# A change to a kernel

A Trainium2 kernel in raw Bass. Each change is traced through the code before it is run; then its result is given, and at the end why.

## The inputs

From the reference program:

~~~python
D_MODEL = 1024
BATCH = 1
SEQ = 1024
DEPTH = 2
GRID_W = 64
CTX_LEN = 256
EPS = 1e-6
F_GROUPS = 4
F_GDIM = 64
F_WIDTH = F_GROUPS * F_GDIM
NA_HEADS = 8
HEAD_DIM = 64
NA_WIDTH = NA_HEADS * HEAD_DIM
NA_WIN_R = 8
NA_WIN_C = 16
ATTN_SCALE = HEAD_DIM ** -0.5
ROPE_BASE = 10000.0
ROPE_HALF = HEAD_DIM // 2
ROPE_PER_AXIS = HEAD_DIM // 4
CONV_WIDTH = 256
CONV_K = 3
N_BRANCH = 3
COL_F = 0
COL_Q = COL_F + F_WIDTH
COL_K = COL_Q + NA_WIDTH
COL_V = COL_K + NA_WIDTH
COL_CX = COL_V + NA_WIDTH
COL_CB = COL_CX + CONV_WIDTH
COL_CC = COL_CB + CONV_WIDTH
COL_G = COL_CC + CONV_WIDTH
IN_WIDTH = COL_G + N_BRANCH * D_MODEL
N_EXPERTS = 16
N_GROUPS = 4
EXPERTS_PER_GROUP = N_EXPERTS // N_GROUPS
TOPK_GROUPS = 1
TOP_K = 2
D_EXPERT = 512
MOE_BLOCK = 128
kernel_name = 'hybrid_fourier_na_conv_grouped_moe_dit'
_drawn_inputs = setup_inputs
def setup_inputs(seed: int = 0) -> dict:
    key = jax.random.key(seed)
    ks = jax.random.split(key, 24)
    D = D_MODEL
    def nrm(k, shape, scale):
        return jax.random.normal(k, shape, jnp.float32) * scale
    return {
        'x': nrm(ks[0], (BATCH, SEQ, D), 1.0),
        'c': nrm(ks[1], (BATCH, D), 1.0),
        'ctx': nrm(ks[2], (BATCH, CTX_LEN, D), 1.0),
        'c_ctx': nrm(ks[3], (D,), 1.0),
        'ada_w': nrm(ks[4], (DEPTH, D, 6 * D), 0.5 * D ** -0.5),
        'ada_b': nrm(ks[5], (DEPTH, 6 * D), 0.02),
        'norm1_g': 1.0 + nrm(ks[6], (DEPTH, D), 0.05),
        'w_in': nrm(ks[7], (DEPTH, D, IN_WIDTH), D ** -0.5),
        'qn_g': 1.0 + nrm(ks[8], (DEPTH, HEAD_DIM), 0.05),
        'kn_g': 1.0 + nrm(ks[9], (DEPTH, HEAD_DIM), 0.05),
        'rpb': nrm(ks[10], (DEPTH, NA_HEADS, 2 * NA_WIN_R - 1, 2 * NA_WIN_C - 1), 0.2),
        'conv_w': nrm(ks[11], (DEPTH, CONV_K, CONV_WIDTH), CONV_K ** -0.5),
        'w_f': nrm(ks[12], (DEPTH, F_WIDTH, D), F_WIDTH ** -0.5),
        'w_na': nrm(ks[13], (DEPTH, NA_WIDTH, D), NA_WIDTH ** -0.5),
        'w_cv': nrm(ks[14], (DEPTH, CONV_WIDTH, D), CONV_WIDTH ** -0.5),
        'w_o': nrm(ks[15], (DEPTH, D, D), D ** -0.5),
        'norm2_g': 1.0 + nrm(ks[16], (DEPTH, D), 0.05),
        'router_w': nrm(ks[17], (D, N_EXPERTS), D ** -0.5),
        'router_b': nrm(ks[18], (N_EXPERTS,), 0.01),
        'w1': nrm(ks[19], (DEPTH, N_EXPERTS, D, D_EXPERT), D ** -0.5),
        'w3': nrm(ks[20], (DEPTH, N_EXPERTS, D, D_EXPERT), D ** -0.5),
        'w2': nrm(ks[21], (DEPTH, N_EXPERTS, D_EXPERT, D), D_EXPERT ** -0.5),
    }
def setup_inputs(seed=0):
    import zlib
    import numpy as np
    out = dict(_drawn_inputs(seed))
    spreads = {}
    factors = {'qn_g': 5.909, 'kn_g': 5.512, 'rpb': 6.499}
    for name, (base, spread) in spreads.items():
        noise = np.random.default_rng([zlib.crc32(name.encode()), seed]).standard_normal(out[name].shape)
        drawn = base * np.exp(spread * noise) if base else spread * noise
        out[name] = __import__('jax').numpy.asarray(drawn.astype(out[name].dtype))
    for name, factor in factors.items():
        out[name] = (out[name] * factor).astype(out[name].dtype)
    return out
~~~

## The kernel

This version passes the check below. Parts that the changes do not touch are left out, as marked.

~~~python
import concourse.bass as bass
from concourse import mybir
from contextlib import ExitStack
import numpy as np
F32 = mybir.dt.float32
F32R = mybir.dt.float32r
I32 = mybir.dt.int32
ALU = mybir.AluOpType
ACT = mybir.ActivationFunctionType
AX = mybir.AxisListType
P = 128
D = 1024
DEPTH = 2
SEQ = 1024
# ... lines 15 to 18 left out
KD = D // P
NTX = SEQ // P
NT = (SEQ + CTX) // P
TOK = SEQ + CTX
# ... lines 23 to 31 left out
BLOCK_R, BLOCK_C = 8, 16
# ... lines 33 to 37 left out
KS = (0, 256, 768, 1280, 1792, 2560)
# ... lines 39 to 43 left out
V_ADAB = V_C + 2 * KD
V_N1 = V_ADAB + DEPTH * 48
# ... lines 46 to 48 left out
V_TOTAL = V_RB + EXP
# ... lines 50 to 57 left out
A_X = 0
A_H = A_X + NT * D
A_ATT = A_H + NT * D
# ... lines 61 to 68 left out
    def __init__(self, sem, base=0):
        self.sem, self.base, self.n = sem, base, 0
    def up(self, instruction, by=1):
# ... lines 72 to 76 left out
def hybrid_backbone(nc, a, out):
    with ExitStack() as es:
# ... lines 79 to 81 left out
        banks = [w[:, 512 * i:512 * i + 512] for w in wide for i in range(2)]
# ... lines 83 to 85 left out
        vec = sb("vec", [P, V_TOTAL])
        mod = sb("mod", [P, DEPTH, 48, 2])
        scale1 = sb("scale1", [P, KD, 2])
# ... lines 89 to 92 left out
        squares = sb("squares", [P, NT])
        state = dict(
# ... lines 95 to 99 left out
            q_rows=nc.dram_tensor("q_rows", [TOK, NAW], F32).ap(),
            k_rows=nc.dram_tensor("k_rows", [TOK, NAW], F32).ap(),
            x_rows=nc.dram_tensor("x_rows", [TOK, D], F32).ap(),
# ... lines 103 to 111 left out
        def sem(name):
            n = names["used"]
            names["used"] += 1
            assert n < STAGE_SEMS
            return stage_semaphores.enter_context(
                nc.semaphore(f"{name}_{names['stage']}", num=sets[names["stage"] % 2][n]))
# ... lines 118 to 130 left out
        def place(at, *dims, dtype=F32):
            skip = at % 8
            start, n = at - skip, int(np.prod(dims)) + skip
            assert start + n <= ARENA
            if (start, n, dtype) not in placed:
                kind = "part" if dtype == F32R else "place"
                placed[start, n, dtype] = nc.alloc_sbuf_tensor_at(f"{kind}_{start}_{n}", [P, n], dtype,
                                                                  offset=arena_base + 4 * start)
            return shaped(placed[start, n, dtype][:, skip:n], dims)
        def part(at, *dims):
            return place(at, *dims, dtype=F32R)
        state["part"] = part
        state["sem"], state["place"], state["clear_last"] = sem, place, clear_last
# ... lines 144 to 157 left out
PLAN_USED = 96
# ... lines 159 to 176 left out
def apart(eng, passed):
    eng.sem_inc(passed, 1)
class Modulations:
    CH = 12
    def __init__(self, s, first, count, weights, rows, order=None):
        self.s, self.weights, self.rows = s, weights, rows
        self.chunks = order or range(first, first + count)
        sem = s["sem"]
# ... lines 185 to 188 left out
        layer, chunk = divmod(self.chunks[i], self.CH)
# ... lines 190 to 193 left out
    def clear_rows(self, dve):
        dve.memset(self.rows, 0.0).then_inc(self.copied, 1)
# ... lines 196 to 206 left out
    def copy(self, dve, i):
# ... lines 208 to 210 left out
        for j in range(4):
            dve.tensor_copy(self.rows[32 * j:32 * j + 2], self.s["banks"][6][32 * j:32 * j + 2, :])\
                .then_inc(self.copied, 1)
    def turn(self, pe, i):
# ... lines 215 to 217 left out
        for t in range(4):
            mm = pe.matmul(self.s["banks"][7][:, 2 * t:2 * t + 2], self.rows[:, t * P:(t + 1) * P],
                           self.s["select"][:], start=True, stop=True)
        mm.then_inc(self.turned, 1)
    def keep(self, dve, i):
        layer, chunk = divmod(self.chunks[i], self.CH)
        dve.wait_ge(self.turned, i + 1)
        at = V_ADAB + layer * 48 + 4 * chunk
        dve.tensor_tensor(self.s["mod"][:, layer, 4 * chunk:4 * chunk + 4, :],
                          self.s["banks"][7][:, 0:8].rearrange("p (t w) -> p t w", w=2),
                          self.s["vec"][:, at:at + 4].unsqueeze(2).broadcast_to([P, 4, 2]), ALU.add)\
            .then_inc(self.kept, 1)
# ... lines 230 to 235 stand in the diff
def arrive_and_project(s, layer, last):
    nc, sem, place, part, vec, mod, banks = (s[k] for k in ("nc", "sem", "place", "part", "vec", "mod", "banks"))
    HI, LO, U = part(A_H, NT, KD, P), part(A_X, NT, KD, P), place(A_U, NT, F_WIDTH)
    X, XN = place(A_H, NT, D), place(A_X, NT, D)
    F, Q, K, V = range(4)
    width = [256, 512, 512, 512]
    raw_at, hi_at = w_rows_at()
    at = A_ATT
    raw = [place(raw_at[c], KD, width[c]) for c in range(4)]
    wlo = [part(raw_at[c], KD, width[c]) for c in range(4)]
    whi = [part(hi_at[c], KD, width[c]) for c in range(4)]
    split_at = {F: 0, V: KD, Q: 2 * KD, K: 3 * KD} if layer == 0 else {Q: 0, K: KD}
    trig = place(at, 2, NTX, HD)
# ... lines 249 to 256 stand in the diff
    rot = [place(at + 2048 + i * 512, 512) for i in range(2)]
    at = A_ATT + 26624
# ... lines 259 to 262 left out
    ssum = place(at, 2, HEADS)
    hroot = place(at + 16, 2, HEADS)
# ... lines 265 to 283 stand in the diff
    s_trig, s_tab, s_mm, s_free, s_vc = sem("trig_loaded"), sem("tables"), sem("row_product"), sem("f_rows"), \
        sem("v_rows")
# ... lines 286 to 292 stand in the diff
        weights = [place(a, KD, 512) for a in (raw_at[Q], hi_at[Q], hi_at[V], A_X + 4 * D)]
        s_ada = [sem(f"ada_w_loaded_{i}") for i in range(FIRST_CHUNKS)]
# ... lines 295 to 304 left out
    with nc.Block() as block:
        @block.sync
        def _(sp):
            s["clear_last"](sp)
            if layer == 0:
                def load_x(t):
                    rows = s["a"]["x"][0][t * P:(t + 1) * P] if t < NTX else \
                        s["a"]["ctx"][0][(t - NTX) * P:(t - NTX + 1) * P]
                    sp.dma_start(X[:, t], rows).then_inc(s_x[t], 16)
                def load_ada(i):
                    sp.dma_start(weights[i], s["a"]["ada_w"][0, (2, 3, 0, 1)[i]]).then_inc(s_ada[i], 16)
                sp.dma_start(vec[:], s["a"]["vectors"]).then_inc(s_vec, 16)
# ... lines 317 to 326 left out
                    if t == 6:
                        sp.dma_start(trig, s["a"]["trig"]).then_inc(s_trig, 16)
# ... lines 329 to 336 stand in the diff
                for t in range(NT):
# ... lines 338 to 343 stand in the diff
                if layer and t < NT:
                    sp.wait_ge(s_up, t + 1)
                    sp.dma_start(s["x_rows"][t * P:(t + 1) * P], X[:, t]).then_inc(s_xst[t % 4], 16)
# ... lines 347 to 351 left out
            for m, (c, t) in enumerate(second):
                if (c, t) == (K, 1):
                    sp.wait_ge(s_mm, N1 + m - 1)
                    for i in range(4):
                        rows = slice(i % 2 * 4, i % 2 * 4 + 4)
                        sp.dma_start(conv_weights(s)[:, i // 2, rows], s["a"]["w_conv"][layer, :, i // 2, rows])\
                            .then_inc(s_ahead, 16)
                sp.wait_ge(s_res, m + 1)
                sp.dma_start(s["q_rows" if c == Q else "k_rows"][t * P:(t + 1) * P], res[(NT + m) % 4])\
# ... lines 361 to 366 left out
            sp.wait_ge(s_ahead, 64)
        @block.tensor
# ... lines 369 to 382 stand in the diff
                    for j in range(4):
                        mm = pe.transpose(banks[4 + 2 * (t % 2) + h][:, j * P:(j + 1) * P],
                                          XN[:, t, (4 * h + j) * P:(4 * h + j + 1) * P], s["ident"][:])
                    mm.then_inc(s_turn, 1)
            def product(n):
                c, t = work[n]
                m = n - N1
                if m < 0:
# ... lines 391 to 397 left out
                    if c == F or last and t >= NTX:
                        pe.wait_ge(s_lo, 2 * t + 2)
                else:
# ... lines 401 to 403 left out
                    elif m == 4:
                        pe.wait_ge(s_free, NF)
                        pe.wait_ge(s_vc, NT)
                    elif m >= 8:
# ... lines 408 to 423 left out
            def pick_rows(n):
# ... lines 425 to 430 left out
                pe.matmul(banks[n % 4][:], pick[:, 2 * v + w], partial[:, i], start=True, stop=True).then_inc(s_b, 1)
            if layer == 0:
# ... lines 433 to 442 left out
                for n in range(5, NR):
                    pick_rows(n)
            if layer:
                for n in range(NR):
# ... lines 447 to 457 left out
        def _(act):
            def round_weights(c, k):
                if k == 0:
                    act.wait_ge(s_w[c], 16)
                act.activation(whi[c][:, k], raw[c][:, k], ACT.Copy).then_inc(s_whi, 1)
# ... lines 463 to 469 stand in the diff
                    act.wait_ge(s_up, t + 1)
                    to = XN[:, t]
                else:
                    act.wait_ge(s_x[t], 16)
                    if t:
                        act.wait_ge(s_x2, t)
                    to = junk
                act.activation(to, X[:, t], ACT.Square, accum_out=sq[:, t:t + 1]).then_inc(s_x2, 1)
                act.wait_ge(s_x2, t + 1)
                act.activation(root[:, t:t + 1], sq[:, t:t + 1], ACT.Sqrt, bias=s["eps"][:, 0:1], scale=1.0 / D)\
                    .then_inc(s_xroot, 1)
            def copy_turned(t):
                if layer:
                    act.wait_ge(s_xst[t % 4], 16 * (t // 4 + 1))
                for h in range(2):
                    act.wait_ge(s_turn, 2 * t + h + 1)
                    act.activation(HI[:, t, 4 * h:4 * h + 4].rearrange("p a b -> p (a b)"),
                                   banks[4 + 2 * (t % 2) + h][:], ACT.Copy).then_inc(s_hi, 1)
            def copy_f(t):
                n = place_of[F, t]
                act.wait_ge(s_mm, n + 1)
                act.activation(U[:, t], banks[n % 4][:, 0:256], ACT.Copy).then_inc(s_free, 1)
            def copy_v(t):
# ... lines 493 to 496 left out
                act.activation(res[t % 4], banks[n % 4][:], ACT.Copy).then_inc(s_vc, 1)
            if layer == 0:
                def copy_partials(i):
                    act.wait_ge(s_prod, i + 1)
                    for j in (2, 3):
                        act.activation(partial[32 * j:32 * j + 2, i], banks[4 + i][32 * j:32 * j + 2, :], ACT.Copy)\
# ... lines 503 to 514 left out
                act.activation(s["silu"][:], vec[:, V_C:V_C + 2 * KD].rearrange("p (k w) -> p k w", w=2),
# ... lines 516 to 519 left out
                measure(0)
# ... lines 521 to 524 left out
                for k in range(KD):
                    round_weights(F, k)
                copy_rows(6)
# ... lines 528 to 536 stand in the diff
                copy_turned(t)
                if layer == 0 and t == 0:
                    for k in range(KD):
                        round_weights(V, k)
                if layer and t == 0:
                    measure(1)
                if t + 2 < NT:
                    measure(t + 2)
                if t == NT - 1:
                    for k in range(KD):
                        round_weights(Q, k)
                if t:
                    copy_v(t - 1)
            if not last:
                copy_f(NT - 1)
            copy_v(NT - 1)
            for m, (c, t) in enumerate(second):
                if c == Q and t < KD:
# ... lines 555 to 563 left out
        def _(dve):
            def leave_weights(c, k):
                dve.wait_ge(s_whi, split_at[c] + k + 1)
                dve.tensor_tensor(wlo[c][:, k], raw[c][:, k], whi[c][:, k].bitcast(F32), ALU.subtract)\
                    .then_inc(s_wlo, 1)
            def update(t):
                dve.wait_ge(s_y[t % 5], 16 * (t // 5 + 1))
                if t == 0:
                    wait_rows(dve, 2, 1)
                dve.tensor_tensor(XN[:, t], XN[:, t], g2[t // NTX], ALU.mult).then_inc(s_gy, 1)
                if t >= NTX:
                    dve.wait_ge(s_x[t], 16)
                dve.wait_ge(s_gy, t + 1)
                dve.tensor_tensor(X[:, t], X[:, t], XN[:, t], ALU.add).then_inc(s_up, 1)
            def scale(t):
                w = t // NTX
# ... lines 580 to 583 left out
                dve.scalar_tensor_tensor(XN[:, t], X[:, t], rstd[:, t:t + 1], gain[w], ALU.mult, ALU.mult)\
                    .then_inc(s_a, 1)
            def norm(t):
                w = t // NTX
# ... lines 588 to 590 left out
                dve.tensor_tensor(XN[:, t], XN[:, t], shift[w], ALU.add).then_inc(s_xn, 1)
            def leave_turned(t):
                for h in range(2):
                    dve.wait_ge(s_hi, 2 * t + h + 1)
                    at = slice(4 * h, 4 * h + 4)
                    if h == 0:
                        dve.wait_ge(s_turn, 2 * t + 2)
# ... lines 598 to 609 stand in the diff
                    for j in (0, 1):
                        dve.tensor_copy(partial[32 * j:32 * j + 2, i], banks[4 + i][32 * j:32 * j + 2, :])\
                            .then_inc(s_part, 1)
# ... lines 613 to 620 left out
                for n in range(4):
                    _, w, h = rows[n]
                    dve.wait_ge(s_b, n + 1)
                    cs = slice(h * 512, (h + 1) * 512)
                    dve.tensor_tensor(gain[w][:, cs], banks[n][:], gain1[:, cs], ALU.mult).then_inc(s_gain, 1)
# ... lines 626 to 628 left out
                dve.wait_ge(s_a, 1)
                wait_rows(dve, 1, 0)
                dve.tensor_tensor(XN[:, 0], XN[:, 0], shift[0], ALU.add).then_inc(s_xn, 1)
# ... lines 632 to 638 stand in the diff
            for t in range(NT):
                if layer and 0 < t < NT - 2:
                    update(t + 2)
# ... lines 642 to 650 left out
            for k in range(KD):
                leave_weights(Q, k)
            RQ = V_QG + layer * 4 * HD
            dve.wait_ge(s_trig, 16)
            dve.tensor_scalar(gq, vec[:, RQ:RQ + HD], HD ** -0.5, None, ALU.mult).then_inc(s_tab, 1)
            for j in range(4):
                g = vec[:, RQ + j * HD:RQ + (j + 1) * HD].unsqueeze(1).broadcast_to([P, NTX, HD])
                if j < 2:
                    dve.tensor_scalar(tabs[:, j], trig[:, j % 2], HD ** -0.5, None, ALU.mult).then_inc(s_tab, 1)
                    dve.wait_ge(s_tab, 2 + 2 * j)
                    dve.tensor_tensor(tabs[:, j], tabs[:, j], g, ALU.mult).then_inc(s_tab, 1)
                else:
                    dve.tensor_tensor(tabs[:, j], trig[:, j % 2], g, ALU.mult).then_inc(s_tab, 1)
            dve.wait_ge(s_tab, 7)
            for m, (c, t) in enumerate(second):
                b = m % 2
                if c == Q and t < KD:
# ... lines 668 to 671 left out
                dve.tensor_reduce(ssum[:, b], sqb[b].rearrange("p (h d) -> p h d", d=HD), AX.X,
                                  ALU.add).then_inc(s_ss, 1)
# ... lines 674 to 678 left out
                dve.tensor_tensor(xr[b].rearrange("p (h d) -> p h d", d=HD),
                                  banks[(4 + m) % 8][:].rearrange("p (h d) -> p h d", d=HD),
                                  rinv[:, b].unsqueeze(2).broadcast_to([P, HEADS, HD]), ALU.mult).then_inc(s_xr, 1)
                dve.wait_ge(s_xr, m + 1)
                if t < NTX:
# ... lines 684 to 686 left out
                    for f in range(2):
                        dve.tensor_tensor(o[:, :, f], v[:, :, 1 - f],
                                          sn[:, f * 32:(f + 1) * 32].unsqueeze(1).broadcast_to([P, HEADS, 32]),
                                          ALU.mult).then_inc(s_rot, 1)
        @block.gpsimd
        def _(pool):
# ... lines 693 to 695 left out
            for m, (c, t) in enumerate(second):
# ... lines 697 to 708 left out
                if t < NTX:
                    rots += 2
                    pool.wait_ge(s_rot, rots)
                    pool.tensor_tensor(res[r], res[r], rot[b], ALU.add).then_inc(s_res, 1)
                else:
                    pool.sem_inc(s_res, 1)
# ... lines 715 to 718 left out
def conv_branch(s, layer, last):
    nc, sem, place, vec, banks = s["nc"], s["sem"], s["place"], s["vec"], s["banks"]
    part = s["part"]
# ... lines 722 to 725 left out
    at = A_ATT + 4096 + 512
# ... lines 727 to 740 left out
    s_x, s_g, s_u, s_y = sem("conv_x"), sem("conv_gate"), sem("conv_u"), sem("conv_y")
    NW = len(spans)
    with nc.Block() as block:
# ... lines 744 to 775 left out
        def _(act):
            for j in range(2):
                for k in range(KD):
                    act.activation(whi[:, j, k], wb[:, j, k], ACT.Copy).then_inc(s_whi, 1)
            for n, (j, (t0, tn, _)) in enumerate(work):
# ... lines 781 to 783 left out
                act.activation(xc[n % 2][:, 0:tn], banks[3 * (n % 2)][:, 0:tn], ACT.Copy).then_inc(s_x, 1)
                act.wait_ge(s_mm, 3 * n + 2)
                act.activation(YC[:, j, t0:t0 + tn], banks[3 * (n % 2) + 1][:, 0:tn], ACT.Copy).then_inc(s_g, 1)
            act.wait_ge(s_g, len(work))
        @block.vector
        def _(dve):
# ... lines 790 to 800 left out
            for n, (j, (t0, tn, off)) in enumerate(work):
                for q in range(3):
                    if q == 2:
                        dve.wait_ge(s_x, n + 1)
# ... lines 805 to 807 left out
                        dve.tensor_tensor(u[:, off + t0:off + t0 + tn], banks[3 * (n % 2) + 2][:, 0:tn],
                                          xc[n % 2][:, 0:tn], ALU.mult).then_inc(s_u, 1)
# ... lines 810 to 834 left out
def fourier_branch(s, layer, last):
    nc, sem, place, banks = s["nc"], s["sem"], s["place"], s["banks"]
    U, FT = place(A_U, NT, F_WIDTH), place(A_FT, 2, TOK)
    H = SEQ // 2
    at = A_R
# ... lines 840 to 847 left out
    at = A_R + 16384
# ... lines 849 to 857 left out
    with nc.Block() as block:
# ... lines 859 to 923 left out
        def _(act):
            for i in range(4):
                act.wait_ge(s_mm, i + 1)
                act.activation(ab[:, i, :], banks[i][:, 0:H], ACT.Copy).then_inc(s_ab, 1)
            for ct in range(2):
                act.wait_ge(s_mm, 5 + ct)
                act.activation(mid[:, ct:ct + 1], banks[ct][:, 0:1], ACT.Copy).then_inc(s_ab, 1)
            for ct in range(2):
                act.wait_ge(s_fm, ct + 1)
                act.activation(odd[ct], banks[5][:, 0:H], ACT.Copy).then_inc(s_odd, 1)
            if not last:
                for i in range(4):
                    act.wait_ge(s_mm, 7 + i)
                    act.activation(ab[:, i, 0:CTX], banks[i][:, 0:CTX], ACT.Copy).then_inc(s_ab, 1)
                act.wait_ge(s_ab, 10)
        @block.vector
        def _(dve):
# ... lines 941 to 949 left out
            for ct in range(2):
                dve.wait_ge(s_fm, ct + 1)
                dve.wait_ge(s_odd, ct + 1)
                dve.tensor_tensor(FT[:, ct, 0:H], banks[4][:, 0:H], odd[ct], ALU.add).then_inc(s_f, 1)
# ... lines 954 to 957 left out
            dve.tensor_copy(FT[:, :, H:H + 1], banks[4][:, 0:2].unsqueeze(2)).then_inc(s_f, 1)
# ... lines 959 to 964 left out
            dve.wait_ge(s_f, 5 if last else 7)
# ... lines 966 to 968 left out
    place = s["place"]
    qs, ks = place(A_QK, NT, P), place(A_QK + TOK, NT, P)
    return qs, ks, [place(A_QK + 2 * TOK + i * BIAS_SLOT, BIAS_SLOT) for i in range(3)]
def load_queries_and_keys(s, sp, pair, last, q_loaded, k_loaded):
# ... lines 973 to 975 left out
    for rb in range(2):
        rows = s["q_rows"][rb * 512:(rb + 1) * 512, cols].rearrange("(r b c) d -> b r c d", r=BLOCK_R, b=4)
# ... lines 978 to 986 left out
def attention(s, layer, last):
    nc, sem, place, banks, wide, ident = s["nc"], s["sem"], s["place"], s["banks"], s["wide"], s["ident"]
    ATT = place(A_ATT, PAIRS, TOK)
    at = A_R
# ... lines 991 to 1000 left out
    at = A_QK + 2 * TOK + 3 * BIAS_SLOT
# ... lines 1002 to 1023 left out
    s_sc, s_bi, s_nm = sem("scores"), sem("biased"), sem("neg_max")
# ... lines 1025 to 1298 left out
    at, n = q * KD + sum(BRANCH_KS[:q]), KD + BRANCH_KS[q]
    sp.dma_start(s["place"](GATE_W_AT[q], n, P), s["a"]["w_gates"][layer, bass.ds(chunk, 1), :, at:at + n]
                 .rearrange("o p k n -> p (o k) n")).then_inc(loaded, 16)
def gates_and_merge(s, layer, last):
    nc, sem, place, banks, part = s["nc"], s["sem"], s["place"], s["banks"], s["part"]
# ... lines 1304 to 1307 left out
    at = A_R + KD * TOK
# ... lines 1309 to 1330 left out
    with nc.Block() as block:
# ... lines 1332 to 1350 left out
        def _(pe):
            pe.sem_inc(s_bm, U)
            with pe.Fori(0, KD - 1, 2) as i:
                for b in range(2):
                    for n, (q, span) in enumerate(work):
                        t0, tn = spans[span]
                        src, ks = branches[q]
# ... lines 1358 to 1425 left out
def broadcast_columns(s, pe, columns, bank):
    for j, col in enumerate(columns):
        mm = pe.matmul(bank[:, j * P:(j + 1) * P], col.broadcast_to([P, P]), s["ident"][:], start=True, stop=True)
    return mm
def mix_and_route(s, layer, last):
    nc, sem, place, vec, mod, banks, part = (s[k] for k in ("nc", "sem", "place", "vec", "mod", "banks", "part"))
# ... lines 1432 to 1434 left out
    at = A_R + KD * TOK
# ... lines 1436 to 1439 left out
    X, H2 = [place(i * D, D) for i in range(3)], [place((3 + i) * D, D) for i in range(3)]
    mul, add = place(6 * D, 2, D), place(8 * D, 2, D)
    HT2 = [place(A_H + t * D, KD, P) for t in range(NQ)]
    junk = [place(A_H + t * D, D) for t in range(NQ)]
    at = A_R + KD * TOK + 8192
# ... lines 1445 to 1455 left out
        at, size = free[0], int(np.prod(dims))
        free[0] += (size + 7) // 8 * 8
        return place(at, *dims)
    S, M, OH = ([cell(*dims) for _ in range(2)] for dims in ((2, EXP), (2, EXP), (2, 2 * EXP)))
    MS = [cell(EXP) for _ in range(2)]
    SB, T1, T2 = cell(2, EXP), cell(2, EXP), cell(2, 2 * EXP)
    hi, both, top, mark = cell(8, 2), cell(8, 2), cell(8), cell(8)
    one, wd, fd = cell(2), cell(2, 2), cell(2, 2)
    sq, root, rstd = cell(NT), cell(NT), cell(NT)
    sc2 = cell(KD, 2)
    nb, acc, nbr, cmp, cols, before = cell(8), cell(EXP), cell(EXP), cell(EXP), cell(8), cell(EXP)
# ... lines 1467 to 1472 left out
    s_b, s_bc, s_sh, s_mul, s_one = sem("mod_rows"), sem("mod_rows_copied"), sem("scale2"), sem("scale2_gain"), \
        sem("ones")
    s_mm, s_t, s_x = sem("out_product"), sem("gated_out"), sem("x_updated")
# ... lines 1476 to 1485 left out
    CM, CB = 4 * KD, 3 * KD
# ... lines 1487 to 1490 left out
    with nc.Block() as block:
        @block.sync
        def _(sp):
            s["clear_last"](sp)
            def load_x(t):
                rows = s["x_rows"][t * P:(t + 1) * P]
                if layer == 0:
                    rows = s["a"]["x"][0][t * P:(t + 1) * P] if t < NTX else \
# ... lines 1499 to 1501 left out
            for i in range(2):
                rows = slice(4 * i, 4 * i + 4)
                sp.dma_start(wo[1][:, rows], s["a"]["w_o"][layer, 1, :, rows]).then_inc(s_w[i], 16)
# ... lines 1505 to 1511 left out
            for t in range(NQ):
                sp.wait_ge(s_x, updated(t))
                sp.dma_start(s["x_rows"][t * P:(t + 1) * P], X[t % 3]).then_inc(s_xst[t % 3], 16)
# ... lines 1515 to 1527 left out
        def _(pe):
            def broadcast(n):
# ... lines 1530 to 1532 left out
                if n >= 4:
                    pe.wait_ge(s_bc, n - 3)
                src = (mod[:, layer, 2 * KD:3 * KD, :], sc2, mod[:, layer, CB:CB + KD, :])[v]
                broadcast_columns(s, pe, [src[:, 4 * h + j, w:w + 1] for j in range(4)], banks[4 + n % 4])\
                    .then_inc(s_b, 1)
# ... lines 1538 to 1549 left out
            def turn(t):
                pe.wait_ge(s_h2, t + 1)
                if t == 0:
                    pe.wait_ge(s_bc, len(broadcasts))
# ... lines 1554 to 1615 left out
        def _(act):
            def round_weights(h, k):
                if h and k % 4 == 0:
                    act.wait_ge(s_w[k // 4], 16)
                act.activation(whi[h][:, k], wo[h][:, k], ACT.Copy).then_inc(s_whi, 1)
            def round_merged(t):
                act.activation(MHI[:, t], MERGED[:, :, t * P:(t + 1) * P], ACT.Copy).then_inc(s_mhi, 1)
# ... lines 1623 to 1633 left out
            def norm(t):
                act.wait_ge(s_x, updated(t))
                act.activation(junk[t], X[t % 3], ACT.Square, accum_out=sq[:, t:t + 1]).then_inc(s_sq, 1)
# ... lines 1637 to 1639 left out
            def copy_rows(n):
                v, w, h = broadcasts[n]
                act.wait_ge(s_b, n + 1)
                act.activation((g1, mul, add)[v][:, w, h * 512:(h + 1) * 512], banks[4 + n % 4][:], ACT.Copy)\
                    .then_inc(s_bc, 1)
# ... lines 1645 to 1664 left out
        def _(dve):
# ... lines 1666 to 1673 left out
            def update(t, h):
                n, cs = order(t, h), slice(h * 512, (h + 1) * 512)
                dve.wait_ge(s_mm, n + 1)
                if n >= 2:
                    dve.wait_ge(s_x, n - 1)
                dve.tensor_tensor(tmp[n % 2], banks[n % 4][:], g1[:, t // NTX, cs], ALU.mult).then_inc(s_t, 1)
# ... lines 1680 to 1682 left out
                dve.tensor_tensor(X[t % 3][:, cs], X[t % 3][:, cs], tmp[n % 2], ALU.add).then_inc(s_x, 1)
            def norm(t):
# ... lines 1685 to 1694 left out
                dve.tensor_tensor(H2[t % 3], H2[t % 3], add[:, w], ALU.add).then_inc(s_h2, 1)
            def choose(p):
# ... lines 1697 to 1725 left out
                dve.tensor_tensor(M[p % 2].rearrange("p t e -> p (t e)"), to[:, 0], to[:, 1], ALU.add).then_inc(s_m, 1)
# ... lines 1727 to 1732 left out
                dve.tensor_tensor(infof[:, 2 * p:2 * p + 2, :, 1].rearrange("p t j -> p j t"), wd,
                                  fd[:, 1].unsqueeze(1).broadcast_to([P, 2, 2]), ALU.mult).then_inc(s_wt, 1)
# ... lines 1735 to 1739 left out
                dve.tensor_tensor(MS[p % 2], MS[p % 2], M[p % 2][:, 1], ALU.add).then_inc(s_ms, 1)
            def locate(p):
                dve.wait_ge(s_pp, p + 1)
                dve.tensor_tensor(SB, banks[7][:, 0:2 * EXP].rearrange("p (t e) -> p t e", e=EXP),
                                  start.unsqueeze(1).broadcast_to([P, 2, EXP]), ALU.add).then_inc(s_rk, 1)
# ... lines 1745 to 1751 left out
            dve.tensor_scalar(sc2, mod[:, layer, CM:CM + KD, :], 1.0, None, ALU.add).then_inc(s_sh, 1)
# ... lines 1753 to 1757 left out
            dve.wait_ge(s_bc, 2 * NW)
# ... lines 1759 to 1761 left out
            for w in range(NW):
                dve.wait_ge(s_bc, 2 * NW + 2 * w + 2)
                dve.tensor_tensor(mul[:, w], mul[:, w], n2, ALU.mult).then_inc(s_mul, 1)
            dve.wait_ge(s_bc, 6 * NW)
# ... lines 1766 to 1785 left out
            dve.tensor_reduce(nb[0:EXP, 0:1], SB[0:EXP, 0, 0:NT], AX.X, ALU.add).then_inc(s_nb, 1)
# ... lines 1787 to 1800 left out
            do(dve.tensor_scalar(before, acc, acc[:, EXP - 1:EXP], 2.0, ALU.is_equal, ALU.mult))
            do(dve.tensor_tensor(before, before, acc, ALU.add))
# ... lines 1803 to 1810 left out
        def _(pool):
# ... lines 1812 to 1825 left out
            for i in range(2, NQ + 3):
                if i + 1 < NQ:
                    leave_merged(i + 1)
                if i % 2 == 0 and i >= 4:
                    send(i - 4)
# ... lines 1831 to 1837 stand in the diff
    wlo, whi = part(A_W13, 2, 2 * KD, DE), part(A_W13 + 16384, 2, 2 * KD, DE)
    w2 = place(A_W13 + 32768, 2, DE // P, D)
    at = 0
    xb = [place(at + i * D, D) for i in range(2)]
    at += 2 * D
    xhi, xlo = [part(at + i * D, KD, P) for i in range(2)], [part(at + (2 + i) * D, KD, P) for i in range(2)]
    xraw = [place(at + (2 + i) * D, KD, P) for i in range(2)]
    at += 4 * D
    yb = [place(at + i * D, D) for i in range(2)]
    at += 2 * D
# ... lines 1848 to 1853 left out
    s_w2 = [sem("w2_loaded_even"), sem("w2_loaded_odd")]
    s_whi, s_split = sem("w13_hi"), sem("w13_split")
# ... lines 1856 to 1861 stand in the diff
    weight = [t[:].bitcast(F32)[:, 1:2] for t in toadd]
    s_tx, s_xh, s_xl, s_h1, s_h3, s_sl, s_g = sem("slots_turned"), sem("slots_hi"), sem("slots_lo"), \
        sem("w1_product"), sem("w3_product"), sem("silu"), sem("gated")
    s_tg, s_gc, s_3c, s_done = sem("gated_turned"), sem("gated_copied"), sem("w3_product_copied"), sem("stores_done")
    s_y, s_yc, s_sp = sem("w2_product"), sem("y_copied"), sem("loads_passed")
    s_pass, s_yz = sem("gathers_passed"), sem("y_zeroed")
    def rounds(eng, body):
        used = eng.value_load(plan[0:1, PLAN_USED:PLAN_USED + 1], min_val=1, max_val=MAXB)
        with eng.Fori(0, ROUNDS) as r:
            with eng.If(used > r * 2):
                body(r)
        return used
    def block_start(eng, n):
        return eng.value_load(plan[0:1, bass.ds(n + PLAN_START, 1)], min_val=0, max_val=EXP * CAP // P) * P
    with nc.Block() as block:
        @block.sync
        def _(sp):
            s["clear_last"](sp)
            for b in range(2):
                sp.sem_inc(s_w2[b], 16)
            for e in range(EXP):
# ... lines 1883 to 1885 left out
                for i in range(PIECES):
                    if e == 0 and i < PIECES // 2:
                        sp.sem_inc(s_w13[0][i], 16)
# ... lines 1889 to 1910 left out
            if not last:
# ... lines 1912 to 1916 left out
                sp.sem_inc(s_room, 1)
# ... lines 1918 to 1923 left out
        def _(pe):
            pe.sem_inc(s_h1, 1)
            pe.sem_inc(s_h3, 1)
            pe.sem_inc(s_y, 2)
# ... lines 1928 to 1953 left out
            def body(r):
# ... lines 1955 to 1957 left out
                for b in range(2):
# ... lines 1959 to 1975 left out
                    for h in range(2):
                        pe.wait_ge(s_yc, r * 4 + (2 * b + h + 1))
# ... lines 1978 to 1982 left out
            used = rounds(pe, body)
            pe.wait_ge(s_h1, (used + 1) // 2 * 2 + 2)
            pe.wait_ge(s_h3, (used + 1) // 2 * 2 + 2)
            pe.wait_ge(s_y, (used + 1) // 2 * 4 + 2)
# ... lines 1987 to 1992 stand in the diff
                act.dma_start(to[:], s["slot_info"][bass.ds(block_start(act, n), P)]).then_inc(loaded, 16)
            for b in range(2):
# ... lines 1995 to 1997 left out
            act.sem_inc(s_sl, 1)
            act.sem_inc(s_gc, 1)
            act.sem_inc(s_3c, 1)
            act.sem_inc(s_yc, 2)
            act.sem_inc(s_xh, 4)
            def copy_turned(half, b, n):
                act.wait_ge(s_tx, n * 2 + (half + 1))
                for to in (xraw[b], xhi[b]):
                    act.activation(to[:, 4 * half:4 * half + 4].rearrange("p a b -> p (a b)"), banks[half][:], ACT.Copy)\
# ... lines 2007 to 2011 left out
            def copy_h3(n):
                act.wait_ge(s_h3, n + 2)
                act.wait_ge(s_g, n + 1)
                act.activation(h3, banks[3][:], ACT.Copy).then_inc(s_3c, 1)
# ... lines 2016 to 2021 left out
            def body(r):
                for b in range(2):
                    act.wait_ge(s_xb[b], r * 16 + 32)
                    apart(act, s_done)
                    load_tokens(togather[b], r * 2 + (b + 4), s_ig[b])
                    act.wait_ge(s_add, r * 32 + (16 * b + 16))
                    apart(act, s_done)
# ... lines 2029 to 2032 left out
                    act.activation(gt.rearrange("p a b -> p (a b)"), banks[4][:], ACT.Copy).then_inc(s_gc, 1)
# ... lines 2034 to 2036 left out
                    for h in range(2):
                        act.wait_ge(s_y, r * 4 + (2 * b + h + 3))
# ... lines 2039 to 2044 stand in the diff
            apart(act, s_done)
        @block.vector
        def _(dve):
            dve.sem_inc(s_split, 2 * PIECES)
# ... lines 2049 to 2058 left out
            if not last:
                raw_at, hi_at = w_rows_at()
                pieces = [(0, F_WIDTH, slice(0, KD))] + [(3, NAW, slice(k, k + 4)) for k in (0, 4)]
                for i, (c, n, ks) in enumerate(pieces):
                    raw, hi, lo = place(raw_at[c], KD, n), part(hi_at[c], KD, n), part(raw_at[c], KD, n)
                    dve.wait_ge(s_ahead[min(i, 1) + 1], 16)
                    if i == 1:
                        dve.wait_ge(s_room, 1)
                    dve.tensor_copy(hi[:, ks], raw[:, ks]).then_inc(s_nhi, 1)
# ... lines 2068 to 2073 stand in the diff
            def leave_turned(half, b, n):
                pool.wait_ge(s_xh, n * 4 + (2 * half + 6))
                at = slice(4 * half, 4 * half + 4)
                pool.tensor_tensor(xlo[b][:, at], xraw[b][:, at], xhi[b][:, at].bitcast(F32), ALU.subtract)\
                    .then_inc(s_xl, 1)
            def gate(n):
                pool.wait_ge(s_sl, n + 2)
                pool.wait_ge(s_3c, n + 2)
                pool.tensor_tensor(gl, h3, sl, ALU.mult).then_inc(s_g, 1)
# ... lines 2083 to 2089 left out
            def add_rows(b):
                pool.indirect_dma_start(out=s["acc"], out_offset=bass.IndirectOffsetOnAxis(toadd[b][:, 0:1], 0),
                                        in_=yb[b], in_offset=None, compute_op=ALU.add).then_inc(s_add, 16)
# ... lines 2093 to 2106 left out
            def body(r):
                for b in range(2):
# ... lines 2109 to 2115 left out
                    pool.wait_ge(s_yc, r * 4 + (2 * b + 4))
# ... lines 2117 to 2120 left out
def combine(s, layer, last):
    nc, sem, place, mod, banks = s["nc"], s["sem"], s["place"], s["mod"], s["banks"]
    X, Y = place(A_H, NT, D), place(A_X, NT, D)
    g2 = place(A_H + NT * D, D)
    s_y = [sem(f"y_rows_{t}") for t in range(NTX)]
    s_b, s_g, s_t3, s_x, s_out, s_go = sem("g2_rows"), sem("g2_copied"), sem("gated_by_g2"), sem("x_done"), \
        sem("out_stored"), sem("adds_passed")
    with nc.Block() as block:
        @block.tensor
        def _(pe):
            for h in range(2):
                cols = [mod[:, layer, 5 * KD + 4 * h + j, 0:1] for j in range(4)]
                broadcast_columns(s, pe, cols, banks[h]).then_inc(s_b, 1)
        @block.scalar
        def _(act):
            for h in range(2):
                act.wait_ge(s_b, h + 1)
                act.activation(g2[:, h * 512:(h + 1) * 512], banks[h][:], ACT.Copy).then_inc(s_g, 1)
        @block.vector
        def _(dve):
            dve.wait_ge(s_g, 2)
            for t in range(NTX):
                dve.wait_ge(s_y[t], 16)
                dve.tensor_tensor(Y[:, t], Y[:, t], g2, ALU.mult).then_inc(s_t3, 1)
                dve.wait_ge(s_t3, t + 1)
                dve.tensor_tensor(X[:, t], X[:, t], Y[:, t], ALU.add).then_inc(s_x, 1)
        @block.sync
        def _(sp):
            s["clear_last"](sp)
            used = sp.value_load(s["plan"][0:1, PLAN_USED:PLAN_USED + 1], min_val=1, max_val=48)
            sp.wait_ge(s["y_added"], (used + 1) // 2 * 32 + 32)
# ... lines 2152 to 2154 left out
            for t in range(NTX):
                sp.wait_ge(s_x, t + 1)
                sp.dma_start(s["out"][0][t * P:(t + 1) * P], X[:, t]).then_inc(s_out, 16)
            sp.wait_ge(s_out, 16 * NTX)
# ... lines 2159 to 2186 left out
def _routing():
# ... lines 2188 to 2195 left out
    rows = np.zeros((P, NT, 2, 2), np.int32)
    rows[..., 0] = (np.arange(P)[:, None] + P * np.arange(NT))[:, :, None]
# ... lines 2198 to 2214 left out
def kernel(**inputs):
# ... lines 2216 to 2224 left out
    for layer in range(DEPTH):
# ... lines 2226 to 2239 left out
    rows = [w_in[:, :, :, a:b].reshape(DEPTH, P, -1) for a, b in zip(KS[:4], KS[1:5])]
# ... lines 2241 to 2270 left out
~~~

## The check

Each version is built for the chip and then run in the instruction-level simulator with its race detector on. The run must end, and the outputs must be finite and agree with the reference within bounds. A version can fail by a data race, a semaphore race, a deadlock, NaN or inf, wrong values, a read of memory that it has not written, or a refusal by the build. The simulator fills memory that was never written with NaN and refuses most reads of bytes that still belong to an earlier tile.

## Change 1, to the kernel above

~~~diff
--- before.py
+++ after.py
@@ -230,6 +230,11 @@
 FIRST_CHUNKS = 4
 CONV_CHUNKS = 16
 FOURIER_CHUNKS = 2 * Modulations.CH - FIRST_CHUNKS - CONV_CHUNKS
+def norm_row(s, v, w):
+    return s["place"]((A_ATT + 3072, w_rows_at()[1][1])[w] + v * D, D)
+def norm_columns(s, layer, v, w, h):
+    src = (s["scale1"][:], s["mod"][:, layer, 0:KD, :], s["mod"][:, layer - 1, 5 * KD:6 * KD, :])[v]
+    return [src[:, 4 * h + j, w:w + 1] for j in range(4)]
 def w_rows_at():
     base = (6144, 14336, 6144, 8192), (12288, 18432, 10240, 22528)
     return [[A_ATT + at for at in part] for part in base]
@@ -249,8 +254,7 @@
     tabs = place(at + 1024, 4, NTX, HD)
     pick, gain1 = place(at + 1024, 4, P), place(at + 1536, D)
     at += 3072
-    rows_of = [[place(at + v * D, D) for v in range(3)], [place(hi_at[Q] + v * D, D) for v in range(3)]]
-    gain, shift, g2 = ([rows_of[w][v] for w in range(2)] for v in range(3))
+    gain, shift, g2 = ([norm_row(s, v, w) for w in range(2)] for v in range(3))
     junk = place(at + 2 * D, D)
     sqb = [place(at + i * 512, 512) for i in range(2)]
     xr = [place(at + 1024 + i * 512, 512) for i in range(2)]
@@ -265,19 +269,23 @@
     rinv = place(at + 32, 2, HEADS)
     root, rstd = place(at + 48, NT), place(at + 64, NT)
     assert at + 80 + HD <= A_U
-    sq, scale1 = s["squares"], s["scale1"]
+    sq = s["squares"]
     first = [(c, t) for t in range(NT) for c in (F, V) if c == V or not last or t < NTX]
     second = [(Q, t) for t in range(NTX if last else NT)] + [(K, t) for t in range(NT)]
     work = first + second
     N1 = len(first)
     NF = sum(c == F for c, _ in first)
     place_of = {item: n for n, item in enumerate(work)}
-    rows = [(v, w, h) for v in ([] if layer == 0 else [2]) + [0, 1] for w in range(2) for h in range(2)]
+    if layer == 0:
+        rows = [(v, w, h) for v in range(2) for w in range(2) for h in range(2)]
+    else:
+        rows = [(v, 1, h) for v in (2, 0, 1) for h in range(2)]
     NR = len(rows)
+    row_bank = [0, 1, 2, 3] + ([0, 1, 2, 3] if layer == 0 else [6, 7])
     def wait_rows(eng, v, w, halves=2):
         if layer == 0:
             eng.wait_ge((s_gain, s_bc)[v], 2 * w + halves)
-        else:
+        elif w:
             eng.wait_ge(s_bc, rows.index((v, w, 1)) + 1)
     s_w = [sem(f"w_in_{'FQKV'[c]}_loaded") for c in range(4)]
     s_x, s_st = {t: sem(f"x_loaded_{t}") for t in range(NTX if layer else 0, NT)}, [sem(f"stored_{i}") for i in range(4)]
@@ -286,7 +294,7 @@
     s_sq, s_ss, s_rt, s_ri, s_xr = sem("q_squared"), sem("q_sums"), sem("q_root"), sem("q_rinv"), sem("q_scaled")
     s_rot, s_sin, s_res = sem("q_rot"), sem("q_sin"), sem("qk_rows")
     s_whi, s_wlo = sem("weights_hi"), sem("weights_lo")
-    s_sc, s_b, s_bc = sem("scale1_done"), sem("norm_rows"), sem("norm_rows_copied")
+    s_b, s_bc = sem("norm_rows"), sem("norm_rows_copied")
     s_x2, s_xroot, s_rstd, s_a, s_xn = sem("x_squared"), sem("x_root"), sem("x_rstd"), sem("x_scaled"), sem("x_normed")
     s_turn, s_hi, s_lo, s_ahead = sem("turned"), sem("hi"), sem("lo"), sem("conv_weights_loaded")
     if layer == 0:
@@ -329,8 +337,6 @@
                 sp.wait_ge(s_prod, FIRST_CHUNKS)
                 load_weights(sp, Q)
             else:
-                for t in range(NTX, NT):
-                    sp.dma_start(X[:, t], s["x_rows"][t * P:(t + 1) * P]).then_inc(s_x[t], 16)
                 used = sp.value_load(s["plan"][0:1, PLAN_USED:PLAN_USED + 1], min_val=1, max_val=48)
                 sp.wait_ge(s["y_added"], (used + 1) // 2 * 32 + 32)
                 apart(sp, s_go)
@@ -338,6 +344,9 @@
                     if t >= 5:
                         sp.wait_ge(s_y[t % 5], 16)
                     sp.dma_start(XN[:, t], s["acc"][t * P:(t + 1) * P]).then_inc(s_y[t % 5], 16)
+                    if t == 3:
+                        for q in range(NTX, NT):
+                            sp.dma_start(X[:, q], s["x_rows"][q * P:(q + 1) * P]).then_inc(s_x[q], 16)
                 sp.dma_start(trig, s["a"]["trig"]).then_inc(s_trig, 16)
                 load_weights(sp, Q)
             for t in range(NT + 2):
@@ -369,14 +378,11 @@
         def _(pe):
             def broadcast(n):
                 v, w, h = rows[n]
-                if v == 0:
-                    pe.wait_ge(s_sc, 2)
-                if n >= 4:
-                    pe.wait_ge(s_bc, n - 3)
-                src = (scale1[:], mod[:, layer, 0:KD, :], mod[:, max(layer - 1, 0), 5 * KD:6 * KD, :])[v]
-                broadcast_columns(s, pe, [src[:, 4 * h + j, w:w + 1] for j in range(4)], banks[n % 4]).then_inc(s_b, 1)
+                broadcast_columns(s, pe, norm_columns(s, layer, v, w, h), banks[row_bank[n]]).then_inc(s_b, 1)
             def turn(t):
                 pe.wait_ge(s_xn, t + 1)
+                if layer and t == 1:
+                    pe.wait_ge(s_bc, NR)
                 if t >= 2:
                     pe.wait_ge(s_lo, 2 * t - 2)
                 for h in range(2):
@@ -463,7 +469,7 @@
             def copy_rows(n):
                 v, w, h = rows[n]
                 act.wait_ge(s_b, n + 1)
-                act.activation((gain, shift, g2)[v][w][:, h * 512:(h + 1) * 512], banks[n % 4][:], ACT.Copy)\
+                act.activation((gain, shift, g2)[v][w][:, h * 512:(h + 1) * 512], banks[row_bank[n]][:], ACT.Copy)\
                     .then_inc(s_bc, 1)
             def measure(t):
                 if layer:
@@ -528,9 +534,9 @@
                 copy_rows(7)
                 measure(1)
             else:
+                measure(0)
                 for n in range(NR):
                     copy_rows(n)
-                measure(0)
             for t in range(NT):
                 if t and (F, t - 1) in place_of:
                     copy_f(t - 1)
@@ -598,12 +604,6 @@
                     dve.tensor_tensor(LO[:, t, at].rearrange("p a b -> p (a b)"), banks[4 + 2 * (t % 2) + h][:],
                                       HI[:, t, at].rearrange("p a b -> p (a b)").bitcast(F32), ALU.subtract)\
                         .then_inc(s_lo, 1)
-            def scale_gain():
-                gains = vec[:, V_N1 + layer * KD:V_N1 + (layer + 1) * KD]
-                dve.tensor_scalar(scale1[:], mod[:, layer, KD:2 * KD, :], 1.0, None, ALU.add).then_inc(s_sc, 1)
-                dve.wait_ge(s_sc, 1)
-                dve.tensor_tensor(scale1[:], scale1[:], gains.unsqueeze(2).broadcast_to([P, KD, 2]),
-                                  ALU.mult).then_inc(s_sc, 1)
             if layer == 0:
                 def copy_partials(i):
                     dve.wait_ge(s_prod, i + 1)
@@ -632,7 +632,6 @@
                 for k in range(KD):
                     leave_weights(F, k)
             else:
-                scale_gain()
                 update(0)
                 norm(0)
                 update(1)
@@ -1831,7 +1830,7 @@
                     send(i - 3)
             pool.wait_ge(s_sent, 32 * NQ)
 def experts(s, layer, last):
-    nc, sem, place, banks, part = s["nc"], s["sem"], s["place"], s["banks"], s["part"]
+    nc, sem, place, banks, part, vec = (s[k] for k in ("nc", "sem", "place", "banks", "part", "vec"))
     MAXB = ((SEQ if last else TOK) * 2 + EXP * (P - 1)) // P
     ROUNDS = (MAXB + 1) // 2
     w13 = place(A_W13, 2, 2 * KD, DE)
@@ -1856,6 +1855,8 @@
     s_xb = [s["pool_dma_sem"](f"slots_loaded_{q}") for q in range(2)]
     s_add = s["y_added"] = s["pool_dma_sem"]("y_added")
     s_ahead, s_free = [sem(f"next_{name}_loaded") for name in ("x", "f", "v")], sem("even_slot_passed")
+    s_tail, s_sc, s_b, s_bc = sem("copies_done"), sem("scale1_done"), sem("norm_rows"), sem("norm_rows_copied")
+    next_rows = [(v, h) for v in (2, 0, 1) for h in range(2)]
     s_nhi, s_nlo, s_room = sem("next_hi"), sem("next_lo"), sem("even_w2_passed")
     s_ig, s_is = ([sem(f"{name}_{q}") for q in range(2)] for name in ("tokens_to_load", "tokens_to_add"))
     togather, toadd = s["togather"], s["toadd"]
@@ -1987,6 +1988,13 @@
             pe.sem_inc(s_h1, 1)
             pe.sem_inc(s_h3, 1)
             pe.sem_inc(s_y, 4)
+            if not last:
+                pe.wait_ge(s_tail, 1)
+                pe.wait_ge(s_sc, 2)
+                for n, (v, h) in enumerate(next_rows):
+                    if n >= 4:
+                        pe.wait_ge(s_bc, n - 3)
+                    broadcast_columns(s, pe, norm_columns(s, layer + 1, v, 0, h), banks[n % 4]).then_inc(s_b, 1)
         @block.scalar
         def _(act):
             def load_tokens(to, n, loaded):
@@ -2039,6 +2047,12 @@
                         act.activation(yb[b][:, h * 512:(h + 1) * 512], banks[6 + h][:], ACT.Copy, scale=weight[b])\
                             .then_inc(s_yc, 1)
             used = rounds(act, body)
+            if not last:
+                act.sem_inc(s_tail, 1)
+                for n, (v, h) in enumerate(next_rows):
+                    act.wait_ge(s_b, n + 1)
+                    act.activation(norm_row(s, v, 0)[:, h * 512:(h + 1) * 512], banks[n % 4][:], ACT.Copy)\
+                        .then_inc(s_bc, 1)
             for b in range(2):
                 act.wait_ge(s_ig[b], ((used + 1) // 2) * 16 + 32)
                 act.wait_ge(s_xb[b], ((used + 1) // 2) * 16 + 32)
@@ -2068,6 +2082,12 @@
                     dve.wait_ge(s_nhi, i + 1)
                     dve.tensor_tensor(lo[:, ks], raw[:, ks], hi[:, ks].bitcast(F32), ALU.subtract).then_inc(s_nlo, 1)
                 dve.wait_ge(s_nlo, len(pieces))
+                gains = vec[:, V_N1 + (layer + 1) * KD:V_N1 + (layer + 2) * KD]
+                dve.tensor_scalar(s["scale1"][:], s["mod"][:, layer + 1, KD:2 * KD, :], 1.0, None, ALU.add)\
+                    .then_inc(s_sc, 1)
+                dve.wait_ge(s_sc, 1)
+                dve.tensor_tensor(s["scale1"][:], s["scale1"][:], gains.unsqueeze(2).broadcast_to([P, KD, 2]),
+                                  ALU.mult).then_inc(s_sc, 1)
         @block.gpsimd
         def _(pool):
             pool.sem_inc(s_g, 1)
~~~

### Trace

1. The diff, hunk by hunk.
 - `norm_row` and `norm_columns` are added. Rows for w=0 sit at `A_ATT + 3072 + v * D`, and rows for w=1 at `w_rows_at()[1][1] + v * D`.
 - `gain, shift, g2` come from `norm_row`; the addresses keep the same form.
 - `rows` for layer 1 becomes six entries, w=1 only. `row_bank` is [0,1,2,3,6,7] there. `wait_rows` waits in layer 1 only when `w` is non-zero.
 - `s_sc` leaves the projection stage.
 - The loads of `X[:, 8]` and `X[:, 9]` move behind the fourth load of `acc`.
 - `broadcast` loses its waits. `turn` gains `pe.wait_ge(s_bc, NR)` at t=1.
 - `copy_rows` reads `banks[row_bank[n]]`.
 - On ScalarE in layer 1, `measure(0)` moves ahead of the `copy_rows` loop.
 - `scale_gain` and its call are removed.
 - `experts` gains `vec`, semaphores `s_tail, s_sc, s_b, s_bc`, and `next_rows`. PE broadcasts six rows into banks 0 to 3, ScalarE copies them to `norm_row(s, v, 0)`, and VectorE writes `scale1`.

2. Addresses first. With NT=10 and D=1024, `A_ATT` is 20480. The w=0 rows cover `A_ATT` offsets 3072 to 6144. `trig` covers 0 to 1024 and `tabs` 1024 to 3072, and raw F weights start at 6144. `junk` at 3072+2048 is the w=0 `g2` row, but `to = junk` is the branch taken when `layer` is 0; layer 1 takes `to = XN[:, t]`. No write in layer 1 reaches the rows through `junk`. For w=1 the address is `hi_at[Q]`, as the removed line had it.

3. Does `scale1` have a writer before its first read? In layer 0 `rows` feeds the `pick_rows` path with `gain1`, and `norm_columns` is called only by `broadcast` and by `experts`. The printed writer is the pair of VectorE instructions in layer 0's `experts`, with `dve.wait_ge(s_sc, 1)` between them and `pe.wait_ge(s_sc, 2)` before the first broadcast there. Layer 1's broadcast comes a stage later. The chunk counts 4 + 16 + 4 equal 2 * 12, so the `mod` columns that `experts` reads are assigned to stages before it. The name and order close.

4. `experts` tail on PE and ScalarE. For n=0 to 3, banks 0 to 3 are written. n=4 waits `s_bc >= 1` and n=5 waits `s_bc >= 2`, so the reuse of banks 0 and 1 follows their copies. ScalarE waits `s_b >= n + 1` before each copy. Is PE safe against earlier ScalarE reads of banks 0 to 3? `act.sem_inc(s_tail, 1)` is a bare increment after `rounds`. The Trainium skill (PSUM) warns that an increment on a sequencer instruction is not a completion signal. The reads of h1 and h3 lead through `s_sl` and `s_3c` into `gate` and `s_g`. The lines that would chain those, and any last prefetched turn, to PE are left out. This stays a possible hazard, not a certain one.

5. The last value of `s_bc` in `experts` is 6, and printed waits reach only 2. ScalarE afterwards waits on `s_ig` and `s_xb`, not on `s_bc`. Whether the end of a Block covers the completion of those copies is not shown. This is again only possible.

6. Layer 1 of the projection, banks. Six broadcasts use banks 0, 1, 2, 3, 6, 7, all distinct, so the removed bank-reuse wait is not needed among them. `turn(0)` writes banks 4 and 5. `turn(1)` writes 6 and 7 and now waits `s_bc >= 6`, after both copies out of 6 and 7. The order of products against `turn(1)` is in left-out lines.

7. Now the ScalarE order in layer 1: `measure(0)`, then `for n in range(NR): copy_rows(n)`. What does `measure(0)` wait for? Its `if layer:` branch opens with `act.wait_ge(s_up, t + 1)`, which is `s_up >= 1` at t=0. `s_up` is raised in VectorE's `update`, by `dve.tensor_tensor(X[:, t], X[:, t], XN[:, t], ALU.add).then_inc(s_up, 1)`.

8. What does `update(0)` need? VectorE in layer 1 starts with `update(0)`, `norm(0)`, `update(1)`. Inside `update(0)`:
 - `dve.wait_ge(s_y[t % 5], 16 * (t // 5 + 1))`, i.e. `s_y[0] >= 16`, met by the first `acc` load.
 - `if t == 0: wait_rows(dve, 2, 1)`.
 - the multiply by `g2[0]`, raising `s_gy` to 1, a wait on it, and then the add that raises `s_up`.

 With v=2, w=1 and layer 1, `wait_rows` takes `elif w:`, which is true, so it waits `s_bc >= rows.index((2, 1, 1)) + 1`. `rows` is (2,1,0), (2,1,1), (0,1,0), (0,1,1), (1,1,0), (1,1,1), so the index is 1 and the wait is `s_bc >= 2`.

9. Who raises `s_bc` in this stage at layer 1? The printed increment is in `copy_rows`: `act.activation(... banks[row_bank[n]][:], ACT.Copy).then_inc(s_bc, 1)`, run by ScalarE after `measure(0)`. This `s_bc` is allocated anew by `sem("norm_rows_copied")` in the stage, so the six increments in `experts` belong to another semaphore and do not count.

10. Is there a way round? ScalarE is held at `s_up >= 1` with `s_bc` at 0. VectorE is held at `s_bc >= 2` with `s_up` at 0. Each engine has one instruction stream in program order, so neither can reach the increment the other needs. PE can raise `s_b` to 6, but that only feeds `copy_rows`. The removed order ran all `copy_rows` before `measure(0)`, so `s_bc` rose before ScalarE needed `s_up`. Had VectorE asked only for w=0, the `elif w:` test would have skipped the wait, but the call still passes 1. The cycle is closed on every schedule.

11. The remaining hunk: SP loads `X[:, 8]` and `X[:, 9]` after the load of t=3, before t=5 waits on `s_y[0] >= 16`, which the first load meets. `update(8)` waits `s_x[8]` before reading `X`. SP adds no cycle of its own.

12. Ranking. The cycle between ScalarE's `measure(0)` and VectorE's `wait_rows(dve, 2, 1)` in layer 1 is certain. The ordering of `s_tail` and the unwaited end of `s_bc` in `experts` come earlier in time, but are only possible and rest on unseen lines. The forecast is a run that stops in layer 1's projection stage, with ScalarE waiting on `s_up` and VectorE on `s_bc`.

Verdict before the run: it deadlocks (chance of passing: 3 in 100).

### Result

The version failed with a data race.

~~~text
PsumBankConflict: PSUM bank conflict (core 0): PE WRITE(wide0) and the earlier Activation READ(wide0) both use PSUM bank 1, partitions 0-31, and nothing orders them: the earlier instruction is Activation instruction #882 and engine PE is only synchronized with Activation instructions through #879.
Prior Instruction I-11430 : ACT Activation out=[dt.float32r@part_3072_1024_9707_set+512:[[1024, 128], [1, 512]]] in=[dt.float32@wide0_set+512:[[1024, 128], [1, 512]], 0, 1, 0] func=ActivationFunctionType.Copy  update:S[slots_hi_6]++1
Current Instruction I-11135 :  PE Matmult out=[dt.float32@wide0_set+512:[[1024, 128], [1, 128]]] in=[dt.float32@ident_set:[[128, 128], [1, 128]], dt.float32@mod_set+88:[[192, 128], [0, 128]]] start_tensor_calc=True stop_tensor_calc=True tile_size=(128, 128) tile_position=(0, 0) 
~~~

## Trying a fix

Step 4: PE's n=1 broadcast (`mod_set+88`, bank 1) meets Activation #882, a `slots_hi` copy; `s_tail` orders only through #879. PE must wait for the last `s_yc` copy, 4 per round plus 2. Also mended: step 10's cycle, with `g2[1]` awaited at NTX, and step 5's `s_bc`.

~~~diff
--- before.py
+++ after.py
@@ -575,5 +575,5 @@
             def update(t):
                 dve.wait_ge(s_y[t % 5], 16 * (t // 5 + 1))
-                if t == 0:
+                if t == NTX:
                     wait_rows(dve, 2, 1)
                 dve.tensor_tensor(XN[:, t], XN[:, t], g2[t // NTX], ALU.mult).then_inc(s_gy, 1)
@@ -1856,5 +1856,5 @@
     s_add = s["y_added"] = s["pool_dma_sem"]("y_added")
     s_ahead, s_free = [sem(f"next_{name}_loaded") for name in ("x", "f", "v")], sem("even_slot_passed")
-    s_tail, s_sc, s_b, s_bc = sem("copies_done"), sem("scale1_done"), sem("norm_rows"), sem("norm_rows_copied")
+    s_sc, s_b, s_bc = sem("scale1_done"), sem("norm_rows"), sem("norm_rows_copied")
     next_rows = [(v, h) for v in (2, 0, 1) for h in range(2)]
     s_nhi, s_nlo, s_room = sem("next_hi"), sem("next_lo"), sem("even_w2_passed")
@@ -1990,5 +1990,5 @@
             pe.sem_inc(s_y, 4)
             if not last:
-                pe.wait_ge(s_tail, 1)
+                pe.wait_ge(s_yc, (used + 1) // 2 * 4 + 2)
                 pe.wait_ge(s_sc, 2)
                 for n, (v, h) in enumerate(next_rows):
@@ -2049,9 +2049,9 @@
             used = rounds(act, body)
             if not last:
-                act.sem_inc(s_tail, 1)
                 for n, (v, h) in enumerate(next_rows):
                     act.wait_ge(s_b, n + 1)
                     act.activation(norm_row(s, v, 0)[:, h * 512:(h + 1) * 512], banks[n % 4][:], ACT.Copy)\
                         .then_inc(s_bc, 1)
+                act.wait_ge(s_bc, len(next_rows))
             for b in range(2):
                 act.wait_ge(s_ig[b], ((used + 1) // 2) * 16 + 32)
~~~

The `yb` copies close ScalarE's body, so the full `s_yc` count, 2 + 4 per round, puts #882 behind PE's wait. In layer 1 `update(0)` reads only the row made earlier, so `s_up` rises before `copy_rows`. The new count agrees with the printed waits of PE and Pool. The remaining risk is the space of the w=0 rows in `experts` and waits in left-out lines, which the first fault hid. Chance of passing: 77 in 100.

The patched version passed the check.

The run confirms that the `s_yc` wait removes the reported conflict and that layer 1 finishes with `wait_rows(dve, 2, 1)` at `NTX`; the patched version was not run on a chip. It cures the fault. The first broadcasts, into banks 0 to 3, now also wait for the last copies out of banks 6 and 7. The try's "must" is too strong: a wait that counts the last `s_xh` increment would order the reported read too, while the full `s_yc` count covers every copy of ScalarE's rounds. The need of the final `s_bc` wait is not proven.

## Why change 1 failed

The Trainium skill (PSUM) gives the deciding rule: a sequencer increment fires once earlier instructions are dispatched, not completed. Before the change PE wrote no bank after its rounds there, so nothing had to order it behind ScalarE's last reads.

A chip could meet the same fault: the skill says a TensorE write overlapping a ScalarE read on one bank and quadrant raises `PSUM_COLLISION` and the read may return wrong data.

The trace in hindsight. Step 4 quoted the right line and the right warning, and even named the "last prefetched turn", then left it as "a possible hazard, not a certain one". The chain that it followed, through `s_sl`, `s_3c` and `s_g`, concerns h1 and h3, whereas `copy_turned` reads `banks[half]`, banks 0 and 1, and signals `s_xh`.

Step 12 then ranked a layer 1 deadlock above it, although layer 0's `experts` runs first and the race detector stops the run there, so its forecast was false.

The cycle of steps 7 to 10 follows from the printed code, but the failing run stopped before it. The patched version removes it: in layer 1 the wait for the w=1 rows of `g2` comes at `t == NTX`, after ScalarE can reach `copy_rows`. Step 5's unwaited `s_bc` is now awaited.

To carry over. When PE reuses PSUM banks after ScalarE or VectorE reads, check that its waits, directly or through a chain, count increments attached to those reads, to later engine instructions of the reading engine or to a drain there; a bare `sem_inc` after the reads, with neither a wait that covers them nor a drain on the reading engine between, proves only their dispatch. Rank faults by the stage that runs first.
